# A change to a kernel

A Trainium2 kernel in raw Bass. Each change is traced through the code before it is run; then its result is given, and at the end why.

## The inputs

From the reference program:

~~~python
D_MODEL = 1024
BATCH = 1
SEQ = 2048
DEPTH = 1
GRID_W = 64
CTX_LEN = 256
RET_HEAD_DIM = 128
RET_WIDTH = D_MODEL // 2
RET_HEADS = RET_WIDTH // RET_HEAD_DIM
RET_CHUNK = 128
RET_EPS = 1e-5
ROPE_BASE = 10000.0
RWKV_HEAD_DIM = 64
RWKV_WIDTH = D_MODEL // 2
RWKV_HEADS = RWKV_WIDTH // RWKV_HEAD_DIM
DECAY_LORA = 64
ICLR_LORA = 64
GATE_LORA = 128
RWKV_EPS = 64e-5
N_EXPERTS = 16
EXPERT_FF = 1024
CAPACITY_FACTOR = 2
N_MOD = 6
NORM_EPS = 1e-6
STATE_SIZES = (RET_WIDTH, RET_WIDTH, RWKV_WIDTH, RWKV_WIDTH, DECAY_LORA, ICLR_LORA)
QUERY_SIZES = (RET_WIDTH, RET_WIDTH, RWKV_WIDTH, GATE_LORA, 2 * D_MODEL)
STATE_COLS = sum(STATE_SIZES)
IN_COLS = STATE_COLS + sum(QUERY_SIZES)
SHIFT_STATE_COLS = 2 * RWKV_WIDTH + DECAY_LORA + ICLR_LORA
SHIFT_QUERY_COLS = RWKV_WIDTH + GATE_LORA
SHIFT_COLS = SHIFT_STATE_COLS + SHIFT_QUERY_COLS
kernel_name = 'hybrid_retention_rwkv7_ecmoe_dit_layer'
_drawn_inputs = setup_inputs
def setup_inputs(seed: int = 0) -> dict:
    key = jax.random.key(seed)
    ks = iter(jax.random.split(key, 32))
    f32 = jnp.float32
    def nrm(shape, scale):
        return scale * jax.random.normal(next(ks), shape, f32)
    L, D = DEPTH, D_MODEL
    ret_init = jnp.log(-jnp.log1p(-(2.0 ** (-5.0 - jnp.arange(RET_HEADS, dtype=f32)))))
    return {
        'x': nrm((BATCH, SEQ, D), 1.0),
        'c': nrm((BATCH, D), 1.0),
        'ctx': nrm((BATCH, CTX_LEN, D), 1.0),
        'c_ctx': nrm((D,), 1.0),
        'w_mod': nrm((L, D, N_MOD * D), 0.5 * D ** -0.5),
        'b_mod': nrm((L, N_MOD * D), 0.02),
        'norm_g': 1.0 + nrm((L, 4, D), 0.05),
        'w_in': nrm((L, D, IN_COLS), D ** -0.5),
        'ret_log_decay': ret_init[None, None, :] + nrm((L, 2, RET_HEADS), 0.1),
        'ret_gn_g': 1.0 + nrm((L, RET_WIDTH), 0.05),
        'rwkv_mu': jax.random.uniform(next(ks), (L, 2, SHIFT_COLS), f32, 0.0, 0.5),
        'rwkv_k_k': 0.85 + nrm((L, RWKV_WIDTH), 0.05),
        'rwkv_k_a': 1.0 + nrm((L, RWKV_WIDTH), 0.05),
        'rwkv_r_k': nrm((L, RWKV_WIDTH), 0.1),
        'rwkv_w0': jax.random.uniform(next(ks), (L, 2, RWKV_WIDTH), f32, -6.0, 0.0),
        'rwkv_w2': nrm((L, 2, DECAY_LORA, RWKV_WIDTH), 0.5 * DECAY_LORA ** -0.5),
        'rwkv_a0': nrm((L, 2, RWKV_WIDTH), 0.1),
        'rwkv_a2': nrm((L, 2, ICLR_LORA, RWKV_WIDTH), ICLR_LORA ** -0.5),
        'rwkv_g2': nrm((L, GATE_LORA, RWKV_WIDTH), GATE_LORA ** -0.5),
        'rwkv_ln_g': 1.0 + nrm((L, RWKV_WIDTH), 0.05),
        'rwkv_ln_b': nrm((L, RWKV_WIDTH), 0.02),
        'w_br_ret': nrm((L, RET_WIDTH, D), RET_WIDTH ** -0.5),
        'w_br_rwkv': nrm((L, RWKV_WIDTH, D), RWKV_WIDTH ** -0.5),
        'w_out': nrm((L, D, D), D ** -0.5),
        'w_router': nrm((L, D, N_EXPERTS), D ** -0.5),
        'w_gate': nrm((L, N_EXPERTS, D, EXPERT_FF), D ** -0.5),
        'w_up': nrm((L, N_EXPERTS, D, EXPERT_FF), D ** -0.5),
        'w_down': nrm((L, N_EXPERTS, EXPERT_FF, D), EXPERT_FF ** -0.5),
    }
def setup_inputs(seed=0):
    import zlib
    import numpy as np
    out = dict(_drawn_inputs(seed))
    spreads = {}
    factors = {'rwkv_ln_b': 7.867, 'rwkv_a0': 3.592, 'rwkv_w2': 2.667}
    for name, (base, spread) in spreads.items():
        noise = np.random.default_rng([zlib.crc32(name.encode()), seed]).standard_normal(out[name].shape)
        drawn = base * np.exp(spread * noise) if base else spread * noise
        out[name] = jnp.asarray(drawn.astype(out[name].dtype))
    for name, factor in factors.items():
        out[name] = (out[name] * factor).astype(out[name].dtype)
    return out
~~~

## The kernel

This version passes the check below. Parts that the changes do not touch are left out, as marked.

~~~python
from contextlib import ExitStack
import numpy as np
import concourse.bass as bass
from concourse import mybir
F32 = mybir.dt.float32
F32R = mybir.dt.float32r
BF16 = mybir.dt.bfloat16
I32 = mybir.dt.int32
U32 = mybir.dt.uint32
ALU = mybir.AluOpType
ACT = mybir.ActivationFunctionType
AX = mybir.AxisListType
P = 128
D = 1024
KT = D // P
CTX, LAT = 256, 2048
TOK = CTX + LAT
# ... lines 18 to 29 left out
Z_RK, Z_RV, Z_K, Z_V, Z_WA, Z_GD, Z_RQ, Z_R, Z_RG, Z_MG = 0, 4, 8, 12, 16, 17, 18, 22, 26, 30
NZ = 46
START = 0
# ... lines 33 to 41 left out
        Room.used.extend(sem for sem, _ in self.sems)
# ... lines 43 to 51 left out
    def sem(self, name, start=None):
        self.sems.append((self.nc.alloc_semaphore(f"{self.tag}__{name}"), self.start if start is None else start))
        return self.sems[-1][0]
    def block(self):
        self.clear()
        for sem, start in self.sems:
# ... lines 58 to 63 left out
    def __init__(self, eng, sem, base=0):
        self.eng, self.sem, self.base, self.n = eng, sem, base, 0
# ... lines 66 to 75 left out
def projection(nc, T):
    EARLY = 2 * D // 256
    with Room(nc, "prj") as room:
# ... lines 79 to 92 left out
        with Room(nc, "mod") as r0:
# ... lines 94 to 99 left out
            zeroed, const_in, rows_in, silu_ok, turn_ok, cond_ok = [r0.sem(n) for n in ("zeroed", "const_in", "rows_in", "silu_ok", "turn_ok", "cond_ok")]
# ... lines 101 to 104 left out
            def _(sp):
                sp.dma_start(ident[:, :], T["ident"]).then_inc(const_in, 16)
                sp.dma_start(pick[:, :], T["pick2"]).then_inc(const_in, 16)
# ... lines 108 to 130 left out
            def _(pe):
                pe.wait_ge(const_in, 32 + START)
# ... lines 133 to 172 left out
def rwkv_chunks(nc, T):
    C = P
    NG, GH = 2, 4
    LEV = 6
    with Room(nc, "rwc") as room:
        sb, sem = room.sb, room.sem
# ... lines 179 to 211 left out
        const_in, scan_in, low_ok, zero_ok, copy_ok = [sem(n) for n in ("const_in", "scan_in", "low_ok", "zero_ok", "copy_ok")]
# ... lines 213 to 230 left out
        def _(sp):
# ... lines 232 to 249 left out
            sp.dma_start(ident[:, :], T["ident"]).then_inc(const_in, 16)
            sp.dma_start(ones2[:, :], T["head_ones2"]).then_inc(const_in, 16)
            sp.dma_start(quad[:, :, :, :], T["quad"]).then_inc(const_in, 16)
            sp.dma_start(first[:, :, :], T["first"]).then_inc(const_in, 16)
            sp.dma_start(level[:, :, :, :], T["level"]).then_inc(const_in, 16)
# ... lines 255 to 336 left out
        def _(act):
# ... lines 338 to 380 left out
            def prologue(at):
# ... lines 382 to 387 left out
                act.wait_ge(const_in, 16 * 5 + START)
# ... lines 389 to 455 left out
        def _(ve):
# ... lines 457 to 522 left out
            def prologue(at):
# ... lines 524 to 531 left out
                ve.wait_ge(const_in, 16 * 5 + START)
                ve.wait_ge(copy_ok, 2 + START)
                starts(0, at, 0)
            def body(i, d, at):
                e = 1 - d
                def state():
# ... lines 538 to 540 left out
                    for o in range(2):
                        r = slice(64 * o, 64 * o + 64)
# ... lines 543 to 579 left out
                for o in range(2):
                    r = slice(64 * o, 64 * o + 64)
# ... lines 582 to 591 left out
        def _(pe):
# ... lines 593 to 607 left out
            def pairs(q, d, at, ahead):
# ... lines 609 to 621 left out
                for j, src in enumerate((beta, kappa)):
                    for o in range(2):
                        r = slice(64 * o, 64 * o + 64)
# ... lines 625 to 641 left out
            def prologue(at):
# ... lines 643 to 646 left out
                pe.wait_ge(const_in, 16 * 5 + START)
# ... lines 648 to 716 left out
            def output_values(e, at, heads):
                for n in heads:
                    r = slice(64 * (n % 2), 64 * (n % 2) + 64)
# ... lines 720 to 726 left out
            def outputs2(e, at):
                pe.wait_ge(S["uc"], at("uc", 1) + START)
                for n in range(WH):
                    r = slice(64 * (n % 2), 64 * (n % 2) + 64)
# ... lines 731 to 733 left out
            def state(e, at):
                pe.wait_ge(S["t32"], at("t32", 1) + START)
                for key, val in ((kappa_t, v_t[e]), (beta_t, U)):
                    for n in range(WH):
                        r, c = slice(64 * (n % 2), 64 * (n % 2) + 64), slice(WD * (n // 2), WD * (n // 2) + WD)
                        at_n = slice(WD * n, WD * n + WD)
# ... lines 740 to 810 left out
def rwkv_output(nc, T):
    NL, B = LAT // P, 4
    with Room(nc, "rwo") as room:
        sb, sem = room.sb, room.sem
# ... lines 815 to 826 left out
        (const_in, eps_ok, ys_ok, s_turned, bn, aggr, rooted, rec, nm_ok, yn_ok, y_turned, bt_turned, bt_ok, b_spread, wn_ok, wb_ok, wg_ok, w_ok) = [
            sem(n) for n in ("const_in", "eps_ok", "ys_ok", "s_turned", "bn", "aggr", "rooted", "rec", "nm_ok", "yn_ok", "y_turned", "bt_turned",
# ... lines 829 to 832 left out
        def _(sp):
# ... lines 834 to 842 left out
            sp.dma_start(ident[:, :], T["ident"]).then_inc(const_in, 16)
            sp.dma_start(spread[:, :, :], T["spread"]).then_inc(const_in, 16)
            with nc.allow_non_contiguous_dma("channel parameters over partitions"):
                for j, n in enumerate(("rwkv_ln_g", "rwkv_ln_b")):
                    sp.dma_start(ln[:, j, :], T[n].rearrange("a (t p) -> p (a t)", p=P)).then_inc(const_in, 16)
# ... lines 848 to 918 left out
        def _(act):
            act.wait_ge(const_in, 64 + START)
# ... lines 921 to 953 left out
        def _(pe):
            pe.wait_ge(const_in, 64 + START)
# ... lines 956 to 987 left out
def branch_products(nc, T):
    W, NB, NM, NS, NG = 512, LAT // 512, KT, 4, 4
    with Room(nc, "brp") as room:
        sb, sem = room.sb, room.sem
# ... lines 992 to 1011 left out
        place = {(n, m, b): 2 * NM * n + j for n in range(NB) for j, (m, b) in enumerate(order(n))}
        @block.sync
        def _(sp):
# ... lines 1015 to 1030 left out
            for n in range(NB):
                if n + 1 < NB:
# ... lines 1033 to 1035 left out
                for m in range(NM):
                    j = n * NM + m
                    if j + NG < NB * NM:
# ... lines 1039 to 1042 left out
            for u in range(2):
                sp.wait_ge(m_out[u], 8 * NM * NB + START)
        @block.gpsimd
        def _(gp):
            for j in range(NB * NM):
# ... lines 1048 to 1053 left out
        def _(act):
# ... lines 1055 to 1066 left out
            for n in range(1, NB):
# ... lines 1068 to 1070 left out
        def _(ve):
# ... lines 1072 to 1079 left out
            for n in range(NB):
                if n + 1 < NB:
# ... lines 1082 to 1093 left out
        def _(pe):
            for n in range(NB):
                u = n % 2
                for i, (m, b) in enumerate(order(n)):
# ... lines 1098 to 1102 left out
                    for k in range(4):
                        if n == 0 and m == 0:
                            pe.wait_ge(w_lo, 4 * b + k + 1 + START)
                        c = slice(m * P, (m + 1) * P)
# ... lines 1107 to 1109 left out
def mixing_to_experts(nc, T):
    with Room(nc, "top", start=0) as room:
        top = {n: room.sb(n, shape) for n, shape in (("A", [P, LAT // 8]), ("ident", [P, P]), ("same", [P, P]), ("before", [P, P]),
                                                     ("blocks", [P, 2 * P]), ("lanes", [P, 5]), ("rep", [P, 4, P]))}
        top["bits"] = room.sb("bits", [P, 15, 3], I32)
        top["ar"] = room.sb("ar", [P, LAT // P, NE])
# ... lines 1116 to 1132 left out
def mixer_output(nc, T, top):
    NL, NW = LAT // P, 6
    with Room(nc, "mxo") as room:
        sb, sem = room.sb, room.sem
# ... lines 1137 to 1154 left out
        (const_in, wr_in, wr_zero, gg_ok, w_hi, w_lo, m_hi, m_lo, made, sums, rooted, rec, sums2, rooted2, rec2, yg_ok, x1_ok, xs_ok, xh_ok) = [
            sem(n) for n in ("const_in", "wr_in", "wr_zero", "gg_ok", "w_hi", "w_lo", "m_hi", "m_lo", "made", "sums", "rooted", "rec", "sums2",
# ... lines 1157 to 1161 left out
        rows = lambda n: slice(n * P, (n + 1) * P)
        block = room.block()
        @block.sync
        def _(sp):
            def load_m(n):
                sp.dma_start(m[n % 2][:, :, :], msrc[:, :, rows(n)]).then_inc(m_in[n % 2], 16)
            def load_x(n):
                sp.dma_start(x[n % 2][:, :], T["tokens"][CTX + n * P:CTX + (n + 1) * P, :]).then_inc(x_in[n % 2], 16)
# ... lines 1170 to 1182 left out
            sp.dma_start(g1[:, :], T["mod_rows"][0:1, 2 * D:3 * D].to_broadcast([P, D])).then_inc(const_in, 16)
            sp.dma_start(ng[:, :], T["norm_g"][0, 1:2, :].to_broadcast([P, D])).then_inc(const_in, 16)
            for n in range(2):
                load_x(n)
            sp.dma_start(sh2[:, :], T["mod_rows"][0:1, 3 * D:4 * D].to_broadcast([P, D])).then_inc(const_in, 16)
            sp.dma_start(sc2[:, :], T["mod_rows"][0:1, 4 * D:5 * D].to_broadcast([P, D])).then_inc(const_in, 16)
            sp.dma_start(gain2[:, :], T["norm_g"][0, 2:3, :].to_broadcast([P, D])).then_inc(const_in, 16)
# ... lines 1190 to 1193 left out
            for n in range(NL):
# ... lines 1195 to 1198 left out
                if n >= 2:
                    put(n - 2)
                    load_x(n)
# ... lines 1202 to 1271 left out
        def _(ve):
# ... lines 1273 to 1281 left out
            ve.wait_ge(const_in, 80 + START)
# ... lines 1283 to 1322 left out
        def _(pe):
            def products(n, half):
# ... lines 1325 to 1329 left out
                c = slice(half * 512, half * 512 + 512)
# ... lines 1331 to 1333 left out
            def first_products():
                pe.wait_ge(m_lo, 1 + START)
                for k in range(KT):
                    pe.wait_ge(w_lo, k + 1 + START)
                    for half in range(2):
                        c = slice(half * 512, half * 512 + 512)
# ... lines 1340 to 1382 left out
def choose(nc, T, top, first):
    SEG = LAT // 8
# ... lines 1385 to 1387 left out
    A, bits, ident, same, before, blocks, lanes, rep, slots = [top[n] for n in (
        "A", "bits", "ident", "same", "before", "blocks", "lanes", "rep", "slots")]
    raw, wh, wl, xg, offs, zero = [first[n] for n in ("raw", "wh", "wl", "xg", "offs", "zero")]
    with Room(nc, "cho") as room:
        sb, sem = room.sb, room.sem
# ... lines 1393 to 1416 left out
        def _(sp):
# ... lines 1418 to 1420 left out
            for n in range(2, LAT // P):
# ... lines 1422 to 1554 left out
def experts(nc, T, top, first):
    NC, W = 6, 512
    ALL = NE * NC
    ZEROED = 16
    START = 1
    with Room(nc, "exp", start=START) as room:
        sb, sem = room.sb, room.sem
# ... lines 1562 to 1594 left out
        def _(gp):
# ... lines 1596 to 1598 left out
            gp.wait_ge(first["zeroed"], 16 * (LAT // P - 2))
# ... lines 1600 to 1620 left out
        def _(pe):
# ... lines 1622 to 1634 left out
            def token_rows(out, s, t, k0, k1, x_high, x_low):
                c = slice(t * P, (t + 1) * P)
# ... lines 1637 to 1714 left out
        def _(ve):
# ... lines 1716 to 1724 left out
            def low(t, n, src=tp):
                ve.wait_ge(x_hi, n * 2 + (t + 1) + START)
                c = slice(t * P, (t + 1) * P)
# ... lines 1728 to 1762 left out
def output(nc, T):
    NL, B, W = LAT // (2 * P), 4, 2
    START = 1
    with Room(nc, "out", start=START) as room:
        sb, sem = room.sb, room.sem
# ... lines 1768 to 1772 left out
        const_in, gg_ok, sums, rooted, rec, mn_ok, o_ok, spent = [sem(n) for n in ("const_in", "gg_ok", "sums", "rooted", "rec", "mn_ok", "o_ok", "spent")]
# ... lines 1774 to 1776 left out
        def _(sp):
# ... lines 1778 to 1781 left out
            sp.dma_start(g2[:, :], T["mod_rows"][0:1, 5 * D:6 * D].to_broadcast([P, D])).then_inc(const_in, 16)
            sp.dma_start(ng[:, :], T["norm_g"][0, 3:4, :].to_broadcast([P, D])).then_inc(const_in, 16)
# ... lines 1784 to 1793 left out
            for u in range(B):
                sp.wait_ge(o_ok, (NL - B + 1 + u) * W + START)
                sp.dma_start(pairs(T["out"], LAT + (u - B) * W * P), o[u][:, :, :]).then_inc(out[u], 16)
# ... lines 1797 to 1811 left out
        def _(ve):
            ve.memset(eps[:, :], EPS)
            ve.wait_ge(const_in, 32 + START)
# ... lines 1815 to 1871 left out
        sb, sem = room.sb, room.sem
# ... lines 1873 to 2207 left out
                    ve.wait_ge(halo_kept, i)
                ve.tensor_copy(xy[:, :, 0:2], halo[:, m, :, :]).then_inc(halo_in, 1)
                ve.wait_ge(halo_in, i + 1)
                if b in (0, 4):
                    ve.memset(xy[:, 0, 2 + n:3 + n], 0.0).then_inc(halo_kept, 1)
                else:
                    ve.tensor_copy(halo[:, m, :, :], xy[:, :, n:n + 2]).then_inc(halo_kept, 1)
                ve.wait_ge(halo_kept, i + 1)
                y = xy[:, 1, 1 + j0:1 + end]
                ve.scalar_tensor_tensor(y, xy[:, 0, j0:end], mu[:, m, 0:1], y, ALU.mult, ALU.add).then_inc(half, 1)
                ve.wait_ge(half, i + 1)
                ve.scalar_tensor_tensor(y, xy[:, 0, j0 + 2:end + 2], mu[:, m, 1:2], y, ALU.mult, ALU.add).then_inc(shifted, 1)
            def keys(t):
                c, i, p = keys_of[t], moved_of[t], ORDER[t][3]
                j0, end, at = span(t)
                n = end - j0
                ve.wait_ge(read, use_of[t, 0] + 1)
                ve.reciprocal(norm[c % 2][:, 0:n], norm[c % 2][:, 0:n]).then_inc(recip, 1)
                ve.wait_ge(recip, c + 1)
                if c >= 2:
                    ve.wait_ge(kkn_out[c % 2], 16 * (c // 2))
                ve.scalar_tensor_tensor(kkn[c % 2][:, 0:n], XY[i % 4][:, 1, 1 + j0:1 + end], nkk[:, p:p + 1], norm[c % 2][:, 0:n],
                                        ALU.mult, ALU.mult).then_inc(kkn_ok, 1)
            ve.memset(epsc[:, :], EPS).then_inc(const_ok, 1)
            ve.memset(tiny[:, :], 1e-12).then_inc(const_ok, 1)
            ve.wait_ge(const_ok, 2)
            ve.wait_ge(zeroed, 2)
            ve.wait_ge(chan_in, 16 * 7)
            ve.tensor_scalar(nkk[:, :], par[:, 0, :], -1.0, None, ALU.mult).then_inc(keep_ok, 1)
            ve.tensor_tensor(keep[:, :], mu[:, :, 0], mu[:, :, 1], ALU.add).then_inc(keep_ok, 1)
            ve.wait_ge(keep_ok, 2)
            ve.tensor_scalar(keep[:, :], keep[:, :], -1.0, 1.0, ALU.mult, ALU.add).then_inc(keep_ok, 1)
            ve.wait_ge(keep_ok, 3)
            inverse(0)
            inverse(1)
            apply(0)
            split_rows(0)
            split_low(0)
            apply(1)
            split_rows(1)
            split_low(1)
            for s in range(S + DRAIN):
                if s + 2 < S:
                    split_low(s + 2)
                if s - 2 in moved_of:
                    shift(s - 2)
                if s - 6 in keys_of:
                    keys(s - 6)
                if s - 1 in norm_at:
                    inverse(norm_at[s - 1])
                if s - 3 in norm_at:
                    apply(norm_at[s - 3])
                if s - 4 in norm_at:
                    split_rows(norm_at[s - 4])
                if s == last_rows + 2:
                    ve.wait_ge(mod_added, LATE)
                    ve.tensor_tensor(late[:, :], mT.rearrange("p (t r) -> p t r", r=2)[:, :, 0], biasT[:, 2 * KT:6 * KT], ALU.add).then_inc(late_ok, 1)
def retention(nc, T):
    C, NB = P, 8
    KS = RD ** -0.5
    LAST = NT - 1
    back = [1, 0] + list(range(LAST, 1, -1))
    with Room(nc, "ret") as room:
        sb, sem = room.sb, room.sem
        ident = sb("ident", [P, P])
        cos, sin = sb("cos", [P, LAT]), sb("sin", [P, LAT])
        lgr, lg = sb("lgr", [P, 2 * RH]), sb("lg", [P, 2 * RH])
        lgc, lgq, whole = sb("lgc", [P, 2, 2]), sb("lgq", [P, 2, 2]), sb("whole", [P, 2, 2])
        tpos, tail, tail2 = sb("tpos", [P, 2]), sb("tail", [P, 2, RH]), sb("tail2", [P, 2, 2, 2])
        rel, cross, dk = sb("rel", [P, 6, C]), sb("cross", [P, 2, 2, C]), sb("dk", [P, 2, 2, C])
        gn, eps = sb("gn", [P, RH]), sb("eps", [P, 1])
        kR = sb("kR", [P, 4, TOK])
        vt = sb("vt", [P, NT, RH * RD])
        Rb = sb("Rb", [P, NT, 2, 2 * RD])
        xb, vb, qR = [[sb(f"{n}{u}", [P, 4, 2 * C]) for u in range(2)] for n in ("xb", "vb", "qR")]
        ra, rb_, rc, re = [sb(n, [P, 2, 2 * C]) for n in ("ra", "rb", "rc", "re")]
        kt, Rf, qf, qb, Sm, os, on, yr = [[sb(f"{n}{u}", [P, 4 * C]) for u in range(2)] for n in ("kt", "Rf", "qf", "qb", "Sm", "os", "on", "yr")]
        st6, mv, sd, rs, nm = [[sb(f"{n}{u}", s) for u in range(2)] for n, s in (
            ("st6", [P, RH, 6]), ("mv", [P, RH, 2]), ("sd", [P, RH]), ("rs", [P, RH]), ("nm", [P, RH]))]
        s_p, o_p = room.ps("s_p", [P, 2, 512]), room.ps("o_p", [P, 2, 512])
# ... lines 2288 to 2294 stand in the diff
        (ra_ok, rb_ok, rc_ok, re_ok, k_rot, q_rot, k_turned, v_turned, ktb_ok, vt_ok, made, Rb_ok) = [sem(n) for n in (
            "ra_ok", "rb_ok", "rc_ok", "re_ok", "k_rot", "q_rot", "k_turned", "v_turned", "ktb_ok", "vt_ok", "made", "Rb_ok")]
        (f_turned, ktf_ok, f_made, Rf_ok, s_made, s_ok, qf_ok, qb_ok, o_made, os_ok, bn, aggr, rooted, rec, nm_ok, on_ok, o_turned, g_ok, y_ok) = [
            sem(n) for n in ("f_turned", "ktf_ok", "f_made", "Rf_ok", "s_made", "s_ok", "qf_ok", "qb_ok", "o_made", "os_ok", "bn", "aggr",
                             "rooted", "rec", "nm_ok", "on_ok", "o_turned", "g_ok", "y_ok")]
        tile = lambda n: slice(n * C, (n + 1) * C)
        pair = lambda b: slice(CTX + b * 2 * C, CTX + (b + 1) * 2 * C)
        lat = lambda b: slice(b * 2 * C, (b + 1) * 2 * C)
        rows = lambda z, n, c: T["zT"][z * P:(z + n) * P, c].rearrange("(q p) t -> p q t", p=P)
        heads = lambda t: t.rearrange("p (h c) -> p h c", h=RH)
        block = room.block()
        @block.sync
        def _(sp):
            def load_v(i, c):
# ... lines 2309 to 2314 stand in the diff
            with nc.allow_non_contiguous_dma("decays of a head pair over the halves of the partitions"):
                for j in range(2):
                    for d in range(2):
                        sp.dma_start(lgc[64 * j:64 * j + 64, d, :],
# ... lines 2319 to 2329 stand in the diff
            for i in range(2, NB + 1):
                sp.wait_ge(v_turned, 2 * (i - 1) + START)
                load_v(i, pair(NB - i))
                if i + 1 <= NB:
                    sp.wait_ge(k_rot, i - 1 + START)
                    load_x(i + 1, Z_RK, NB - i - 1)
            def load_q(b):
                i = NB + 1 + b
                if b == 0:
                    sp.wait_ge(k_rot, NB - 1 + START)
                elif b == 1:
                    sp.wait_ge(k_rot, NB + START)
                else:
                    sp.wait_ge(q_rot, b - 1 + START)
                load_x(i, Z_RQ, b)
            def load_g(b):
                i = NB + 1 + b
                if b < 2:
                    sp.wait_ge(v_turned, 2 * (i - 1) + START)
                else:
                    sp.wait_ge(y_ok, 2 * (b - 1) + START)
                sp.dma_start(vb[i % 2][:, :, :], rows(Z_RG, 4, pair(b))).then_inc(v_in[i % 2], 16)
            for b in range(2):
                load_q(b)
                load_g(b)
            for n in range(LAT // C):
                if n % 2 == 0 and n // 2 + 2 < NB:
                    load_q(n // 2 + 2)
                sp.wait_ge(y_ok, n + 1 + START)
                sp.dma_start(T["yrT"][:, tile(n)].rearrange("(q p) t -> p q t", p=P), heads(yr[n % 2][:, :])).then_inc(y_out[n % 2], 16)
                if n % 2 and n // 2 + 2 < NB:
                    load_g(n // 2 + 2)
            for u in range(2):
                sp.wait_ge(y_out[u], 8 * (LAT // C) + START)
        @block.gpsimd
        def _(gp):
            gp.memset(Rb[:, 0, :, :], 0.0).then_inc(zeroed, 1)
            gp.memset(Rf[0][:, :], 0.0).then_inc(zeroed, 1)
            gp.wait_ge(tables, 1 + START)
            for n in range(2, NT):
                u, b, h = n % 2, (n - 2) // 2, n % 2
                src = qR[b % 2][:, :, h * C:(h + 1) * C].rearrange("p (q a) t -> p q a t", a=2)
                gp.wait_ge(q_rot, b + 1 + START)
                if n >= 4:
                    gp.wait_ge(o_made, n - 3 + START)
                for d, (q, ok) in enumerate(((qf, qf_ok), (qb, qb_ok))):
                    out = q[u][:, :].rearrange("p (q a t) -> p q a t", q=2, a=2)
                    gp.tensor_tensor(out, src, cross[:, d, :, None, :].to_broadcast([P, 2, 2, C]), ALU.mult).then_inc(ok, 1)
        @block.scalar
        def _(act):
            act.wait_ge(const_in, 16 * 7 + START)
            act.activation(lgr[:, :], lgr[:, :], ACT.Exp).then_inc(logs, 1)
            act.activation(lgc[:, :, :], lgc[:, :, :], ACT.Exp).then_inc(logs, 1)
            act.wait_ge(logs, 2 + START)
            act.activation(lg[:, :], lgr[:, :], ACT.Copy, scale=-1.0).then_inc(logs, 1)
            act.activation(lgq[:, :, :], lgc[:, :, :], ACT.Copy, scale=-1.0).then_inc(logs, 1)
            act.wait_ge(logs, 4 + START)
            act.activation(whole[:, :, :], lgq[:, :, :], ACT.Exp, scale=float(C)).then_inc(tails, 1)
            for d in range(2):
                for h in range(RH):
                    act.activation(tail[:, d, h:h + 1], tpos[:, d:d + 1], ACT.Exp, scale=lg[:, RH * d + h:RH * d + h + 1]).then_inc(tails, 1)
            def values(i):
                act.wait_ge(v_turned, i + 1 + START)
                act.activation(vt[:, back[i], :], vpa[i % 2], ACT.Copy).then_inc(vt_ok, 1)
            values(0)
            values(1)
            act.wait_ge(table_in, 32 + START)
            for d in range(2):
                for q in range(2):
                    ins = act.activation(cross[:, d, q, :], rel[:, 4 + d, :], ACT.Exp, scale=lgq[:, d, q:q + 1])
            ins.then_inc(tables, 1)
            for d in range(2):
                for h in range(RH):
                    ins = act.activation(heads(os[d][:, :])[:, 2 * (h % 2) + h // 2, :], rel[:, d, :], ACT.Exp, scale=lg[:, RH * d + h:RH * d + h + 1])
            ins.then_inc(tables, 1)
            for i in range(2, NT):
                values(i)
            def keys(n):
                act.wait_ge(f_turned, n + 1 + START)
                if n >= 2:
                    act.wait_ge(f_made, n - 1 + START)
                else:
                    act.wait_ge(made, LAST + START)
                for h in range(RH):
                    q, j = h // 2, h % 2
                    view = lambda t: t.rearrange("p (q a j f) -> p q j a f", q=2, a=2, j=2)[:, q, j]
                    ins = act.activation(view(kt[n % 2][:, :]), view(kp[n % 2][:, :]), ACT.Copy, scale=tail[:, 0, h:h + 1])
                ins.then_inc(ktf_ok, 1)
            def gates(b):
                i = NB + 1 + b
                act.wait_ge(v_in[i % 2], 16 * (i // 2 + 1) + START)
                for h in range(RH):
                    ins = act.activation(vb[i % 2][:, h, :], vb[i % 2][:, h, :], ACT.Copy, scale=gn[:, h:h + 1])
                ins.then_inc(g_ok, 1)
            act.wait_ge(tail_ok, 2 + START)
            for n in range(3):
                keys(n)
            act.wait_ge(dk_ok, 1 + START)
            for n in range(2, NT):
                u = n % 2
                if u == 0:
                    gates((n - 2) // 2)
                act.wait_ge(o_made, n - 1 + START)
                if n >= 4:
                    act.wait_ge(on_ok, n - 3 + START)
                act.activation(os[u][:, :].rearrange("p (j c) -> p j c", j=2), o_p[:, :, 0:2 * C], ACT.Copy).then_inc(os_ok, 1)
                if n + 1 < LAST:
                    keys(n + 1)
                act.wait_ge(aggr, n - 1 + START)
                if n >= 4:
                    act.wait_ge(rec, n - 3 + START)
                act.activation(sd[u][:, :], mv[u][:, :, 1], ACT.Sqrt, bias=eps[:, :]).then_inc(rooted, 1)
        @block.vector
        def _(ve):
            ve.memset(eps[:, :], RET_EPS).then_inc(zeroed, 1)
            def turn_by_angle(out, x, b, n, done):
                c, s = cos[:, None, lat(b)].to_broadcast([P, 2, 2 * C]), sin[:, None, lat(b)].to_broadcast([P, 2, 2 * C])
                x1, x2 = [x[:, :, :].rearrange("p (q a) t -> p a q t", a=2)[:, a] for a in range(2)]
                o1, o2 = [out.rearrange("p (q a) t -> p a q t", a=2)[:, a] for a in range(2)]
                if n:
                    ve.wait_ge(k_rot, min(n, NB) + START)
                if n > NB:
                    ve.wait_ge(q_rot, n - NB + START)
                ve.tensor_tensor(ra[:, :, :], x1, c, ALU.mult).then_inc(ra_ok, 1)
                ve.tensor_tensor(rb_[:, :, :], x2, s, ALU.mult).then_inc(rb_ok, 1)
                ve.tensor_tensor(rc[:, :, :], x1, s, ALU.mult).then_inc(rc_ok, 1)
                ve.tensor_tensor(re[:, :, :], x2, c, ALU.mult).then_inc(re_ok, 1)
                ve.wait_ge(rb_ok, n + 1 + START)
                ve.tensor_tensor(o1, ra[:, :, :], rb_[:, :, :], ALU.subtract)
                ve.wait_ge(re_ok, n + 1 + START)
                ve.tensor_tensor(o2, rc[:, :, :], re[:, :, :], ALU.add).then_inc(done, 1)
# ... lines 2461 to 2467 stand in the diff
                ve.wait_ge(x_in[i % 2], 16 * (i // 2 + (i % 2)) + START)
                if b >= 2:
                    ve.wait_ge(s_made, 2 * (b - 1) + START)
                    ve.wait_ge(qf_ok, 2 * (b - 1) + START)
                    ve.wait_ge(qb_ok, 2 * (b - 1) + START)
                turn_by_angle(qR[b % 2][:, :, :], xb[i % 2], b, NB + b, q_rot)
            slot = lambda i: Rb[:, (0 if i < 0 else 1 if i == 0 else back[i + 1]), :, :]
            def keys(i):
                u = i % 2
                ve.wait_ge(k_turned, i + 1 + START)
                if i >= 2:
                    ve.wait_ge(made, i - 1 + START)
                ve.tensor_tensor(kt[u][:, :].rearrange("p (e f) -> p e f", f=64), kpa[u].rearrange("p (e f) -> p e f", f=64),
                                 tail2[:, :, :, :].rearrange("p q a j -> p (q a j)")[:, :, None].to_broadcast([P, 8, 64]), ALU.mult).then_inc(ktb_ok, 1)
            def state(i):
                ve.wait_ge(made, i + 1 + START)
                if i:
                    ve.wait_ge(Rb_ok, i + START)
                for q in range(2):
# ... lines 2487 to 2492 stand in the diff
            for a in range(2):
                ins = ve.tensor_copy(tail2[:, :, a, :], tail[:, 1, :].rearrange("p (q j) -> p q j", j=2))
            ins.then_inc(tail_ok, 1)
# ... lines 2496 to 2507 stand in the diff
                    ve.wait_ge(tables, 2 + START)
                    for d in range(2):
                        ve.tensor_tensor(heads(os[d][:, :]), heads(os[d][:, :]), rel[:, 2 + d, None, :].to_broadcast([P, RH, C]), ALU.mult).then_inc(masked, 1)
                if i == 8:
                    ve.wait_ge(masked, 2 + START)
                    ve.tensor_tensor(os[0][:, :], os[0][:, :], os[1][:, :], ALU.add).then_inc(masked, 1)
                if i == 10:
                    ve.wait_ge(masked, 3 + START)
                    ve.tensor_scalar(dk[:, :, :, :].rearrange("p j q t -> p (j q t)"), os[0][:, :], KS, None, ALU.mult).then_inc(dk_ok, 1)
            rotate_q(0)
            state(LAST - 1)
            def forward(n):
                ve.wait_ge(f_made, n + 1 + START)
                if n:
                    ve.wait_ge(Rf_ok, n + START)
                if n >= 3:
                    ve.wait_ge(o_made, n - 2 + START)
                for q in range(2):
                    c = slice(q * 256, (q + 1) * 256)
                    ins = ve.scalar_tensor_tensor(Rf[1 - n % 2][:, c], Rf[n % 2][:, c], whole[:, 0, q:q + 1], rp[:, c], ALU.mult, ALU.add)
                ins.then_inc(Rf_ok, 1)
            def scores(n):
                u = n % 2
                ve.wait_ge(s_made, n - 1 + START)
                if n >= 4:
                    ve.wait_ge(o_made, n - 3 + START)
                ve.tensor_tensor(Sm[u][:, :].rearrange("p (j c) -> p j c", j=2), s_p[:, :, 0:2 * C],
                                 dk[:, :, :, :].rearrange("p j q t -> p j (q t)"), ALU.mult).then_inc(s_ok, 1)
            def gate(n):
                u, b = n % 2, (n - 2) // 2
                ve.wait_ge(o_turned, n - 1 + START)
                ve.wait_ge(g_ok, b + 1 + START)
                if n >= 4:
                    ve.wait_ge(y_out[u], 16 * ((n - 2) // 2) + START)
                ve.tensor_tensor(heads(yr[u][:, :]), heads(tp[:, :]), vb[(NB + 1 + b) % 2][:, :, u * C:(u + 1) * C], ALU.mult).then_inc(y_ok, 1)
            def normed(n):
                u = n % 2
                ve.wait_ge(os_ok, n - 1 + START)
                if n >= 4:
                    ve.wait_ge(aggr, n - 3 + START)
                for h in range(RH):
                    ins = ve.bn_stats(st6[u][:, h, :], heads(os[u][:, :])[:, h, :])
                ins.then_inc(bn, 1)
                ve.wait_ge(bn, n - 1 + START)
                if n >= 4:
                    ve.wait_ge(rooted, n - 3 + START)
                    ve.wait_ge(on_ok, n - 3 + START)
                for h in range(RH):
                    ins = ve.bn_aggr(mv[u][:, h, :], st6[u][:, h, :])
                ins.then_inc(aggr, 1)
            def scaled(n):
                u = n % 2
                ve.wait_ge(rooted, n - 1 + START)
                ve.reciprocal(rs[u][:, :], sd[u][:, :]).then_inc(rec, 1)
                ve.wait_ge(rec, n - 1 + START)
                if n >= 4:
                    ve.wait_ge(o_turned, n - 3 + START)
                for h in range(RH):
                    hn = 2 * (h % 2) + h // 2
                    ins = ve.tensor_scalar(heads(on[u][:, :])[:, h, :], heads(os[u][:, :])[:, hn, :], mv[u][:, hn, 0:1], rs[u][:, hn:hn + 1],
                                           ALU.subtract, ALU.mult)
                ins.then_inc(on_ok, 1)
            forward(0)
            forward(1)
            scores(2)
            for n in range(2, NT):
                if n < LAST:
                    forward(n)
                if n % 2 == 0 and (n - 2) // 2 + 1 < NB:
                    rotate_q((n - 2) // 2 + 1)
                if n < LAST:
                    scores(n + 1)
                normed(n)
                if n > 2:
                    gate(n - 1)
                scaled(n)
            gate(LAST)
        @block.tensor
        def _(pe):
            mm = pe.matmul
            pe.wait_ge(const_in, 16 * 7 + START)
            def turn(i):
# ... lines 2590 to 2599 left out
                if b == 0:
                    pe.wait_ge(kc_in, 16 + START)
# ... lines 2602 to 2625 left out
            def turn_keys(n):
                if n >= 2:
                    pe.wait_ge(ktf_ok, n - 1 + START)
                if n >= 2:
                    pe.wait_ge(k_rot, NB - (n - 2) // 2 + START)
# ... lines 2631 to 2640 left out
            def scores(n):
# ... lines 2642 to 2647 left out
                for q in range(2):
                    for a in range(2):
                        for j in range(2):
                            r = slice(64 * j, 64 * j + 64)
# ... lines 2652 to 2654 left out
            def outputs(n):
# ... lines 2656 to 2669 left out
                for q in range(2):
                    for a in range(2):
                        for x, st in ((qf[u], Rf[u][:, q * 256:(q + 1) * 256]), (qb[u], Rb[:, n, q, :])):
                            for j in range(2):
                                r = slice(64 * j, 64 * j + 64)
# ... lines 2675 to 2703 left out
def tile_order():
    ctx = [(Z_K + p, "k", p, ACT.Copy) for p in range(4)] + [(Z_WA, "wa", 0, ACT.Copy)] + [(Z_V + p, "v", p, ACT.Copy) for p in range(4)]
    plain = [(Z_RK + p, "z", 0, ACT.Copy) for p in range(8)]
# ... lines 2707 to 2720 left out
def shape_constants():
    f = np.float32
    out = {"ident": np.eye(P, dtype=f)}
    t = np.arange(LAT)
    inv = 10000.0 ** (-np.arange(32, dtype=f) / 32)
    ang = np.concatenate([(t // 64)[:, None] * inv, (t % 64)[:, None] * inv], -1).astype(f)
    out["cosT"] = np.tile(np.cos(ang).T, (2, 1)).astype(f)
    out["sinT"] = np.tile(np.sin(ang).T, (2, 1)).astype(f)
    s, u = np.arange(P)[:, None], np.arange(P)[None, :]
    quad, level, first = np.zeros((P, 2, 4, P), f), np.zeros((P, 2, 6, P), f), np.zeros((P, 2, P), f)
    for d in range(2):
# ... lines 2732 to 2734 left out
        for l in range(7):
            b = 1 << l
            near = (s // (2 * b) == u // (2 * b)) & (s // b != u // b) & later
            if l == 0:
                first[:, d] = near
            else:
                level[:, d, l - 1] = near.T
    out.update(quad=quad, level=level, first=first)
# ... lines 2743 to 2769 left out
SCRATCH = {"mod_rows": [2, MOD], "zT": [NZ * P, TOK], "kS": [HALF, TOK], "kkn": [HALF, TOK], "kka": [HALF, TOK], "vS": [HALF, TOK],
           "rS": [HALF, TOK], "rrk": [HALF, TOK], "gT": [HALF, LAT], "waS": [P, TOK], "y": [2, HALF, TOK], "bonus": [2, TOK, WH],
           "kTr": [HALF, TOK], "qTr": [HALF, TOK], "Rb": [NT, P, RH, P], "yrT": [HALF, LAT], "ywT": [HALF, LAT], "mixT": [D, LAT],
           "x1": [LAT, D], "xh": [LAT, XW], "moe": [LAT, D]}
# ... lines 2774 to 2790 left out
def build(nc, arrays):
    T = {n: nc.dram_tensor(f"in_{n}", list(v.shape), I32 if v.dtype == np.int32 else F32, kind="ExternalInput").ap()
         for n, v in arrays.items()}
    for n, shape in SCRATCH.items():
        T[n] = nc.dram_tensor(f"s_{n}", shape, F32).ap()
    T["out"] = nc.dram_tensor("out", [LAT, D], F32, kind="ExternalOutput").ap()
# ... lines 2797 to 2800 left out
def kernel(**inputs):
# ... lines 2802 to 2808 left out
    return res.results[0]["out"].reshape(1, LAT, D)
~~~

## The check

Each version is built for the chip and then run in the instruction-level simulator with its race detector on. The run must end, and the outputs must be finite and agree with the reference within bounds. A version can fail by a data race, a semaphore race, a deadlock, NaN or inf, wrong values, a read of memory that it has not written, or a refusal by the build. The simulator fills memory that was never written with NaN and refuses most reads of bytes that still belong to an earlier tile.

## Change 1, to the kernel above

~~~diff
--- before.py
+++ after.py
@@ -2288,7 +2288,7 @@
         kp = [room.ps(f"kp{u}", [P, 512]) for u in range(2)]
         rp, tp = room.ps("rp", [P, 512]), room.ps("tp", [P, 512])
         kpa, vpa, rpa = [s_p[:, u, :] for u in range(2)], [o_p[:, u, :] for u in range(2)], [rp[:, :], tp[:, :]]
-        const_in, table_in, trig_in, kc_in = sem("const_in"), sem("table_in"), sem("trig_in"), sem("kc_in")
+        const_in, table_in, trig_in, far_in, kc_in = [sem(n) for n in ("const_in", "table_in", "trig_in", "far_in", "kc_in")]
         x_in, v_in = [[sem(f"{n}{u}") for u in range(2)] for n in ("x_in", "v_in")]
         y_out = [sem(f"y_out{u}") for u in range(2)]
         (zeroed, logs, tails, tail_ok, tables, masked, dk_ok) = [sem(n) for n in ("zeroed", "logs", "tails", "tail_ok", "tables", "masked", "dk_ok")]
@@ -2309,6 +2309,10 @@
                 sp.dma_start(vb[i % 2][:, :, :], rows(Z_RV, 4, c)).then_inc(v_in[i % 2], 16)
             def load_x(i, z, b):
                 sp.dma_start(xb[i % 2][:, :, :], rows(z, 4, pair(b))).then_inc(x_in[i % 2], 16)
+            load_x(1, Z_RK, NB - 1)
+            near, far = slice((NB - 2) * 2 * C, LAT), slice(0, (NB - 2) * 2 * C)
+            sp.dma_start(cos[:, near], T["cosT"][:, near]).then_inc(trig_in, 16)
+            sp.dma_start(sin[:, near], T["sinT"][:, near]).then_inc(trig_in, 16)
             sp.dma_start(ident[:, :], T["ident"]).then_inc(const_in, 16)
             sp.dma_start(tpos[:, :], T["tail_pos"]).then_inc(const_in, 16)
             sp.dma_start(lgr[:, :], T["ret_log_decay"].rearrange("a d h -> a (d h)").to_broadcast([P, 2 * RH])).then_inc(const_in, 16)
@@ -2319,11 +2323,10 @@
                                      T["ret_log_decay"][:, d, :].rearrange("a (q j) -> a j q", j=2)[:, j, :].to_broadcast([64, 2])).then_inc(const_in, 16)
             sp.dma_start(kR[:, :, 0:CTX], rows(Z_RK, 4, slice(0, CTX))).then_inc(kc_in, 16)
             load_v(0, slice(0, CTX))
-            load_x(1, Z_RK, NB - 1)
+            load_x(2, Z_RK, NB - 2)
             load_v(1, pair(NB - 1))
-            sp.dma_start(cos[:, :], T["cosT"]).then_inc(trig_in, 16)
-            sp.dma_start(sin[:, :], T["sinT"]).then_inc(trig_in, 16)
-            load_x(2, Z_RK, NB - 2)
+            sp.dma_start(cos[:, far], T["cosT"][:, far]).then_inc(far_in, 16)
+            sp.dma_start(sin[:, far], T["sinT"][:, far]).then_inc(far_in, 16)
             sp.dma_start(rel[:, :, :], T["rel"]).then_inc(table_in, 16)
             with nc.allow_non_contiguous_dma("channel parameters over partitions"):
                 sp.dma_start(gn[:, :], T["ret_gn_g"].rearrange("a (t p) -> p (a t)", p=P)).then_inc(table_in, 16)
@@ -2461,7 +2464,7 @@
             def rotate_k(i):
                 b = NB - i
                 ve.wait_ge(x_in[i % 2], 16 * (i // 2 + (i % 2)) + START)
-                ve.wait_ge(trig_in, 32 + START)
+                ve.wait_ge(trig_in if i <= 2 else far_in, 32 + START)
                 turn_by_angle(kR[:, :, pair(b)], xb[i % 2], b, i - 1, k_rot)
             def rotate_q(b):
                 i = NB + 1 + b
@@ -2487,6 +2490,8 @@
                     ins = ve.scalar_tensor_tensor(slot(i)[:, q, :], slot(i - 1)[:, q, :], whole[:, 1, q:q + 1], rpa[i % 2][:, q * 256:(q + 1) * 256],
                                                   ALU.mult, ALU.add)
                 ins.then_inc(Rb_ok, 1)
+            for i in (1, 2):
+                rotate_k(i)
             ve.wait_ge(tails, 9 + START)
             ve.tensor_scalar(tail[:, :, :], tail[:, :, :], KS, None, ALU.mult).then_inc(tail_ok, 1)
             ve.wait_ge(tail_ok, 1 + START)
@@ -2496,12 +2501,11 @@
             ve.wait_ge(tail_ok, 2 + START)
             ve.wait_ge(zeroed, 3 + START)
             keys(0)
-            rotate_k(1)
             keys(1)
             state(0)
             for i in range(2, LAST):
-                if i % 2 == 0 and i // 2 < NB:
-                    rotate_k(i // 2 + 1)
+                if i % 2 == 0 and i // 2 + 2 <= NB:
+                    rotate_k(i // 2 + 2)
                 keys(i)
                 state(i - 1)
                 if i == 6:
~~~

### Trace

**Step 1. The hunks in order.**
- Hunk 1: adds a semaphore `far_in` beside `const_in, table_in, trig_in, kc_in`.
- Hunk 2: on the sync queue, `load_x(1, ...)` becomes the first DMA. It is followed by the `near` columns of `cos` and `sin`, on `trig_in`.
- Hunk 3: `load_x(2, ...)` takes the old place of `load_x(1, ...)`. The `far` columns of `cos` and `sin` follow, on `far_in`.
- Hunk 4: `rotate_k(i)` waits on `trig_in` for `i <= 2` and on `far_in` after that.
- Hunk 5: `rotate_k(1)` and `rotate_k(2)` run before the `tails` wait on the vector engine.
- Hunk 6: the old `rotate_k(1)` goes, and the loop now calls `rotate_k(i // 2 + 2)` while that is at most NB. Buffers touched: `xb`, `ra`, `rb_`, `rc`, `re`, `kR`, `cos`, `sin`. No PSUM bank changes.

**Step 2. Do the two pieces cover the tables?** NB is 8 and C is 128, so `(NB - 2) * 2 * C` is 1536. `near` is 1536:2048 and `far` is 0:1536, with no overlap and no gap in LAT = 2048. `rotate_k(1)` has b = 7 and reads `lat(7)` = 1792:2048. `rotate_k(2)` has b = 6 and reads 1536:1792. Both lie inside `near`. `rotate_k(3)` has b = 5 and reads 1280:1536, inside `far`; `rotate_k(8)` has b = 0 and reads 0:256. Every wait names the piece that it reads.

**Step 3. Are the counts sound with two DMAs per semaphore?** The Trainium skill's DMA page warns that an intermediate value does not tell which bytes have landed. `trig_in` gets 16 + 16 and the wait is for 32; `far_in` likewise. Each value is the full total, so both copies are complete.

`const_in` still gets `ident`, `tpos`, `lgr` and four `lgc` pieces, which is seven, matching `16 * 7`. `kc_in` is untouched.

**Step 4. Does `rotate_q` still know its tables?** `rotate_q` has no table wait of its own. `rotate_q(0)` reads 0:256 and `rotate_q(7)` reads 1792:2048. The vector engine has by then passed `trig_in` at 32 in `rotate_k(1)` and `far_in` at 32 in `rotate_k(3)`. These stand earlier in the same vector stream, so all reads are covered.

**Step 5. Which load does each x wait see?** The wait is `16 * (i // 2 + (i % 2))`. For i = 1 it is 16 on `x_in[1]`; i = 2 gives 16 on `x_in[0]`; i = 3 gives 32 on `x_in[1]`; i = 8 gives 64 on `x_in[0]`. Load 1 goes to parity 1 and load 2 to parity 0, so moving them leaves each semaphore's own order alone.

Could load 3 add to `x_in[1]` before load 1 is observed? The sync loop at i = 2 does `sp.wait_ge(k_rot, i - 1 + START)`, which needs `k_rot` 1, and that comes after `rotate_k(1)` passed its wait. At i = 7, load 8 waits for `k_rot` 6, so `rotate_k(6)` has finished with `xb[0]`. The increments stay ordered against the waits, and no buffer is overwritten early.

**Step 6. Scratch reuse between the back-to-back rotations.** `turn_by_angle` for i = 2 has n = 1 and starts with `ve.wait_ge(k_rot, min(n, NB) + START)`, so `k_rot` must be 1. That increment sits on the write of `o2`, issued after `o1`, and the skill's PSUM page describes the vector queue as strict FIFO. The products of rotation 2 therefore overwrite `ra`, `rb_`, `rc` and `re` after rotation 1 has used them. The waits `rb_ok` n + 1 and `re_ok` n + 1 become 1 and 2, in call order 1, 2, ..., 8, then the q rotations with n = 8 and up. The numbering still matches, because the sequence of calls is the same.

**Step 7. Does the loop still make all eight rotations?** i = 2 calls rotation 3, i = 4 calls 4, and i = 12 calls 8. At i = 14, 14 // 2 + 2 = 9 exceeds 8 and nothing is called. With 1 and 2 up front there are eight calls, each once. `rotate_q(0)` after the loop waits for `k_rot` 8, which is reached.

**Step 8. Can a rotation one step earlier block the vector engine for ever?** At i = 2, `rotate_k(3)` needs load 3. The sync engine issues that after `v_turned` 2 and `k_rot` 1. `k_rot` already holds 2. The vector engine has issued `keys(0)` and `keys(1)`, the latter behind `ve.wait_ge(k_turned, i + 1 + START)` at 2.

In general, at i = 2j rotation j + 2 needs load j + 2, hence `v_turned` 2j and `k_rot` j. `keys(2j - 1)` is already past `k_turned` 2j. So the tensor engine has turned the keys of index 2j - 1.

The middle trip i = 8 (j = 4) needs `v_turned` 8, after `keys(7)`. The last trip i = 12 needs `v_turned` 12, after `keys(11)`. The body of `turn` is partly left out. The printed consumers of the value turn are `values(i)` on the scalar engine, which waits on `v_turned` and, before `values(2)`, on `table_in`; that stretch has no wait on later vector work. `load_v(j)`, which feeds index 2j - 1, waits only for `v_turned` 2(j - 1). No printed cycle closes.

**Step 9. Is anything needed at the top of the vector stream not yet available?** `rotate_k(1)` and `rotate_k(2)` need `x_in` and `trig_in` only. All their DMAs precede the first `sp.wait_ge`, so sync issues them unconditionally. They do not need `zeroed`, `tails` or PSUM. `tails` is produced by the scalar engine from `const_in` and `zeroed` by memsets, none of which waits on rotations.

**Step 10. Early writes to `kR`.** `kR[:, :, pair(7)]` is columns 2048:2304 and `pair(6)` is 1792:2048. The context DMA writes 0:256, which is disjoint. Nothing earlier in this room reads those columns, and later tensor reads count `k_rot`, which rises in the same order.

**Step 11. Operand legality and space.** The new DMA slices keep a unit last step, 512 and 1536 floats wide over 128 partitions. No buffer is added. One semaphore is added to roughly fifty here, against the 256 on the core, of which some are reserved; how rooms free theirs is left out.

**Step 12. Weighing.** No fault follows from the printed lines. The riskiest new access is the read of `cos[:, lat(5)]` by `rotate_k(3)` under split loading; it is closed by `ve.wait_ge(trig_in if i <= 2 else far_in, 32 + START)`. The remaining doubt is the tighter chain through `v_turned` in the unseen body of `turn`. The forecast is a pass.

Verdict before the run: it passes the check (chance of passing: 93 in 100).

### Result

The version passed the check. It also gave the right result on a Trainium2 chip.

## Why change 1 passed

A near version failed with a semaphore race:

~~~text
SemaphoreRace: SP (I-31999) increments semaphore 127:ret__trig_in from 32 to 48 and is not ordered after DVE (I-32470)'s wait for it >= 32, which can be met by SP (I-31986) (incremented it to 16), SP (I-31987) (incremented it to 32) and also by SP (I-31987) (incremented it to 32) and this update: on hardware the wait may pass after either.
~~~

From that version to this one:

~~~diff
--- before.py
+++ after.py
@@ -2289,5 +2289,5 @@
         rp, tp = room.ps("rp", [P, 512]), room.ps("tp", [P, 512])
         kpa, vpa, rpa = [s_p[:, u, :] for u in range(2)], [o_p[:, u, :] for u in range(2)], [rp[:, :], tp[:, :]]
-        const_in, table_in, trig_in, kc_in = sem("const_in"), sem("table_in"), sem("trig_in"), sem("kc_in")
+        const_in, table_in, trig_in, far_in, kc_in = [sem(n) for n in ("const_in", "table_in", "trig_in", "far_in", "kc_in")]
         x_in, v_in = [[sem(f"{n}{u}") for u in range(2)] for n in ("x_in", "v_in")]
         y_out = [sem(f"y_out{u}") for u in range(2)]
@@ -2326,6 +2326,6 @@
             load_x(2, Z_RK, NB - 2)
             load_v(1, pair(NB - 1))
-            sp.dma_start(cos[:, far], T["cosT"][:, far]).then_inc(trig_in, 16)
-            sp.dma_start(sin[:, far], T["sinT"][:, far]).then_inc(trig_in, 16)
+            sp.dma_start(cos[:, far], T["cosT"][:, far]).then_inc(far_in, 16)
+            sp.dma_start(sin[:, far], T["sinT"][:, far]).then_inc(far_in, 16)
             sp.dma_start(rel[:, :, :], T["rel"]).then_inc(table_in, 16)
             with nc.allow_non_contiguous_dma("channel parameters over partitions"):
@@ -2465,5 +2465,5 @@
                 b = NB - i
                 ve.wait_ge(x_in[i % 2], 16 * (i // 2 + (i % 2)) + START)
-                ve.wait_ge(trig_in, (32 if i <= 2 else 64) + START)
+                ve.wait_ge(trig_in if i <= 2 else far_in, 32 + START)
                 turn_by_angle(kR[:, :, pair(b)], xb[i % 2], b, i - 1, k_rot)
             def rotate_q(b):
~~~

The weak place is the split of the `cos` and `sin` loads. The sync queue issues the near and the far pairs with no wait between them, while the first two rotations need only the near columns 1536:2048.

The near version counted all four copies on `trig_in` and waited for 32 when `i <= 2`, otherwise 64. The message prints that fault: DVE I-32470 waits for >= 32, I-31986 and I-31987 bring the count to 16 and 32, and I-31999 raises it from 32 to 48 unordered after that wait. Likely these are the near `cos`, near `sin` and far `cos` copies; the message gives only ids.

The DMA page gives the hardware reason: the SDMA engines finish independently, so a later copy's early increments can fill the count while an earlier copy is still landing. `rotate_k(1)` could then read near columns not yet loaded. That stale read is not run.

Here the far copies increment `far_in`, and the wait is `ve.wait_ge(trig_in if i <= 2 else far_in, 32 + START)`. Each semaphore receives exactly 16 + 16, so 32 is the final total and no later increment can stand in for a missing one. `rotate_k(3)`, at 1280:1536, waits for the far pair. The rule comes from the message; the DMA page supports it.

The trace in hindsight. The forecast was right. Step 3 decided it: each semaphore's total equals its wait, which is what the near version broke on `trig_in`.

Step 8 is false in "`load_v(j)`, which feeds index 2j - 1, waits only for `v_turned` 2(j - 1)". Each load holds two tiles, so `load_v(0)` feeds indices 0 and 1, and index 2j - 1 comes from `load_v(j - 1)`. That load, from `load_v(2)` on, waits for `v_turned` 2(j - 2). On the sync queue it can also stand behind an earlier `k_rot` wait, so "only" is wrong too. The conclusion survives, since the true requirement is earlier.

Step 8 also rested on the left-out body of `turn`; the completed run settles that doubt about a hang.

To carry over. When a table load is split so that early readers wait for one part, check that each waited value is the full total of its semaphore, or that later increments are ordered after the wait or after the increments that it counted.
